# A change to a kernel

A Trainium2 kernel in raw Bass. Each change is traced through the code before it is run; then its result is given, and at the end why.

## The inputs

From the reference program:

~~~python
D_MODEL = 1024
BATCH = 1
SEQ = 256
DEPTH = 1
N_MEM = 256
GDN_HEADS = 4
GDN_DK = 128
GDN_DV = 128
GDN_CONV = 4
GDN_CHUNK = 64
DIFF_HEADS = 4
DIFF_DQK = 64
DIFF_DV = 2 * DIFF_DQK
Q_BLOCK = 128
XA_HEADS = 4
XA_DH = D_MODEL // XA_HEADS
N_EXPERTS = 32
TOP_K = 4
D_FF = D_MODEL
SWIGLU_ALPHA = 1.702
SWIGLU_LIMIT = 7.0
MOE_BLOCK = 128
LN_EPS = 1e-5
RMS_EPS = 1e-6
DEEPNORM_ALPHA = (2 * DEPTH) ** 0.25
DEEPNORM_BETA = (8 * DEPTH) ** -0.25
GDN_QK_W = GDN_HEADS * GDN_DK
GDN_V_W = GDN_HEADS * GDN_DV
DIFF_QK_W = DIFF_HEADS * 2 * DIFF_DQK
DIFF_V_W = DIFF_HEADS * DIFF_DV
MIX_WIDTH = GDN_V_W + DIFF_V_W
IN_SIZES = (GDN_QK_W, GDN_QK_W, GDN_V_W, GDN_V_W, GDN_HEADS, GDN_HEADS, DIFF_QK_W, DIFF_QK_W, DIFF_V_W)
IN_COLS = sum(IN_SIZES)
kernel_name = 'hybrid_gdn_diffattn_memxattn_moe_deepnorm'
~~~

The reference program's inputs, by name, type and shape:

~~~text
x: float32 [1, 256, 1024]
mem: float32 [1, 256, 1024]
w_in: float32 [1, 1024, 3592]
gdn_conv_w: float32 [1, 4, 1, 1536]
gdn_a_log: float32 [1, 4]
gdn_dt_bias: float32 [1, 4]
gdn_norm_w: float32 [1, 128]
diff_lq1: float32 [1, 64]
diff_lk1: float32 [1, 64]
diff_lq2: float32 [1, 64]
diff_lk2: float32 [1, 64]
diff_norm_w: float32 [1, 128]
w_out: float32 [1, 1024, 1024]
ln1_g: float32 [1, 1024]
ln1_b: float32 [1, 1024]
xa_wq: float32 [1, 1024, 1024]
xa_wk: float32 [1, 1024, 1024]
xa_wv: float32 [1, 1024, 1024]
xa_wo: float32 [1, 1024, 1024]
ln2_g: float32 [1, 1024]
ln2_b: float32 [1, 1024]
router_w: float32 [1, 1024, 32]
router_b: float32 [1, 32]
exp_w_gate: float32 [1, 32, 1024, 1024]
exp_b_gate: float32 [1, 32, 1024]
exp_w_up: float32 [1, 32, 1024, 1024]
exp_b_up: float32 [1, 32, 1024]
exp_w_down: float32 [1, 32, 1024, 1024]
exp_b_down: float32 [1, 32, 1024]
ln3_g: float32 [1, 1024]
ln3_b: float32 [1, 1024]
~~~

## The kernel

This version passes the check below. Parts that the changes do not touch are left out, as marked.

~~~python
from contextlib import ExitStack
import numpy as np
import concourse.bass as bass
from concourse import mybir
F32 = mybir.dt.float32
I32 = mybir.dt.int32
ALU = mybir.AluOpType
ACT = mybir.ActivationFunctionType
AX_X = mybir.AxisListType.X
P = 128
D_MODEL = 1024
SEQ = 256
TB = SEQ // P
KC = D_MODEL // P
HALF = D_MODEL // 2
# ... lines 16 to 28 left out
XA_SCALE = 256 ** -0.5
NEG = -3.0e38
N_EXPERTS = 32
# ... lines 32 to 38 stand in the diff
C_QK, C_VZ, C_BA, C_DQK, C_DV, IN_COLS = 0, 1024, 2048, 2056, 3080, 3592
K_ID, K_IOTA, K_UT, K_US, K_ONE, K_CM, K_SOLVE = 0, 128, 192, 320, 448, 576, 960
R_KEY, R_AT, R_KEYCOL, R_E, R_MINUS_E = 0, 32, 65, 66, 67
# ... lines 42 to 46 left out
K_END = K_RANK + N_RANK
def rank_at_position():
    heavy, light = list(range(FIRST_EXPERTS, 16)), list(range(16, N_EXPERTS))
# ... lines 50 to 59 stand in the diff
    c = np.arange(P)[None, :]
    out = np.zeros((P, K_END), np.float32)
    out[:, K_ID:K_ID + P] = r == c
# ... lines 63 to 81 left out
def unit_table():
# ... lines 83 to 92 left out
    u += [("WS", "D"), ("sc3_0", "D"), ("sc3_1", "D"), ("km2", "A"), ("aT2", "A"), ("O1", "A")]
    u += [("km3", "A"), ("aT3", "A"), ("vm0", "A"), ("OD0", "A"), ("OD1", "A"), ("vm1", "A")]
    u += [("mixT0", "A"), ("mixT1", "D"), ("mixT2", "A"), ("mixT3", "D")]
    u += [("h0", "D"), ("h1", "D"), ("h2", "D"), ("x1T0", "A"), ("x1T1", "A"), ("h3", "D"), ("x1T2", "A"), ("x1T3", "D")]
    u += [("xq0", "A"), ("xq1", "A"), ("xs0", "D"), ("xq2", "A"), ("xs1", "D"), ("xq3", "A"), ("xs2", "D")]
# ... lines 98 to 110 stand in the diff
    return UNIT_AT[name] % 8
def before_in_bank(name):
    return LAST_USE[name] if name in LAST_USE else UNITS[UNIT_AT[name] - 8][0]
def emptied(name):
    at = UNIT_AT[name]
# ... lines 116 to 125 left out
SLOTS = 6
G0, U0, G1, U1, D0, D1 = range(6)
ROLE_INPUT = ["exp_w_gate", "exp_w_up", "exp_w_gate", "exp_w_up", "exp_w_down", "exp_w_down"]
ROLE_FOLLOWS = [13, 14, 11, 12, 15, 16]
ROLE_RELEASES = [13, 13, 15, 15, 16, 17]
ROLE_SLOT = [i % SLOTS for i in ROLE_FOLLOWS]
GATE, UP, DOWN = range(3)
# ... lines 133 to 137 left out
SLOT_COLS = 4 * D_MODEL
ROLE_EARLIER = [sum(i % SLOTS == s for i in range(N_ATT)) for s in ROLE_SLOT]
def trunk_kernel(nc, d, out):
    ctx = ExitStack()
    with ctx:
        def sb(name, cols, dt=F32, rows=P):
            return ctx.enter_context(nc.sbuf_tensor(name, [rows, cols], dt))
        def sem(name):
            return ctx.enter_context(nc.semaphore(name))
# ... lines 147 to 156 left out
        main = sb("main", sum(cols for _, cols in main_cols))
        region, start = {}, {}
        for name, cols in main_cols:
            start[name] = sum(region[n].shape[1] for n in region)
            region[name] = main[:, start[name]:start[name] + cols]
        (ring, conv_out, sz, memT_mem, mem_mem, dqk, dv, lt_mem, km, vm, kv_mem, xT_mem, ln_mem, m1_mem, at_mem, x_sb,
         tail_mem, conv_in) = (region[n] for n, _ in main_cols)
        odd_slot = {G0: start["conv_out"], U0: start["dqk"], G1: start["memT_mem"], U1: start["km"],
                    D0: start["kv_mem"], D1: start["ln_mem"]}
        def weights_at(role, odd):
# ... lines 167 to 173 stand in the diff
        xT = xT_mem[:, :].rearrange("p (k t) -> p k t", k=KC)
        mem3 = mem_mem[:, :].rearrange("p (b n) -> p b n", b=TB)
        memT = memT_mem[:, :].rearrange("p (k t) -> p k t", k=KC)
        cin = conv_in[:, :].rearrange("p (c t) -> p c t", c=CONV_CHUNKS)
        cout = conv_out[:, :].rearrange("p (c t) -> p c t", c=CONV_CHUNKS)
        qn, kn, vT = cout[:, 0:4, :], cout[:, 4:8, :], cout[:, 8:12, :]
        def pairs(mem, at, n=PAIRS):
# ... lines 181 to 201 left out
        ident = kst[:, K_ID:K_ID + P]
        upper = kst[:, K_UT:K_UT + P]
        strict = kst[:, K_US:K_US + P]
        ones = kst[:, K_ONE:K_ONE + P]
        causal = kst[:, K_CM:K_CM + 3 * P]
        iota = kst[:, K_IOTA:K_IOTA + TABLE]
# ... lines 208 to 213 left out
        products = conv_out[:, 1024:1280]
        diag, diag_X, diag_XT = (conv_out[:, 256 * i:256 * (i + 1)].rearrange("p (g c) -> p g c", g=PAIRS) for i in (5, 6, 7))
        ln_g, ln_b = ln_mem[:, 0:D_MODEL], ln_mem[:, D_MODEL:2 * D_MODEL]
        ln3_at = weights_at(G0, False)
        ln3_g, ln3_b = ring[:, ln3_at:ln3_at + D_MODEL], ring[:, ln3_at + D_MODEL:ln3_at + 2 * D_MODEL]
        at = [0]
# ... lines 220 to 230 left out
        begs = take(8)
# ... lines 232 to 242 left out
        mv_fin = [mv, take(2)]
        rstd_fin = [rstd, take(1)]
# ... lines 245 to 248 left out
        nblk, cumc = take(2), take(2)
        filling, own_key, rank, position = (take(1)[0:N_EXPERTS, :] for _ in range(4))
# ... lines 251 to 255 left out
        M, G, pos = (take(64) for _ in range(3))
# ... lines 257 to 271 left out
        erow = conv_in[0:1, 576:576 + 2 * TABLE]
        keys, at_rank, through_position, at_position = (
            conv_in[0:N_EXPERTS, at:at + n] for at, n in ((704, 32), (736, 32), (768, 32), (800, 33)))
        block_steps = conv_in[0:N_EXPERTS, 840:840 + SEQ // CAP - 1]
        mg, mu = (conv_in[:, 256 * i:256 * (i + 1)].rearrange("p (j f s) -> p j f s", j=4, f=2) for i in (4, 5))
        router_w = conv_in[:, 2048:2048 + KC * N_EXPERTS]
        router_w3 = router_w.rearrange("p (k e) -> p k e", k=KC)
        biased_w3 = at_mem[:, 0:KC * N_EXPERTS].rearrange("p (k e) -> p k e", k=KC)
        router_sums = at_mem[:, 256:256 + 2 * N_EXPERTS]
        x2T = [mem.rearrange("p (k t) -> p k t", k=KC) for mem in (at_mem, m1_mem)]
# ... lines 282 to 285 left out
        gsel_rows = conv_in[:, 2816:3072].rearrange("p (b s) -> p b s", b=TB)
        y_sb = tail_mem[:, 0:512]
        ebias = tail_mem[:, 512:1024]
        hT = kst[:, K_UT:K_UT + 256].rearrange("p (j f s) -> p j f s", j=4, f=2)
        selw = kst[:, K_CM + P:K_CM + P + TB * CAP].rearrange("p (b s) -> p b s", b=TB)
# ... lines 291 to 296 stand in the diff
        def bank(name):
            return banks[bank_at(name)]
        acc = [[bank(f"acc{2 * b + h}") for h in range(2)] for b in range(TB)]
        gu_bank, xgT_bank = bank("xg0"), bank("xgT0")
        guT_bank = y_bank = bank("etab")
        xg_bank = gselT_bank = bank("cum")
        unit_filled = sem("unit_filled")
        act_emptied = sem("act_emptied")
        dve_emptied = sem("dve_emptied")
        ring_full = [sem(f"ring_full{s}") for s in range(SLOTS)]
        odd_full = [sem(f"odd_full{role}") for role in range(6)]
        even_pair = [sem(f"even_pair{i}") for i in range(3)]
        odd_pair = {i: sem(f"odd_pair{i}") for i in (UP, DOWN)}
# ... lines 310 to 316 left out
        ld_ln = sem("ld_ln")
        y_zero = sem("y_zero")
        alpha_ready = sem("alpha_ready")
# ... lines 320 to 322 left out
        gu0_used = sem("gu0_used")
# ... lines 324 to 342 left out
        a_ready = sem("a_ready")
        mix_ready = sem("mix_ready")
        ln_ready = sem("ln_ready")
# ... lines 346 to 352 stand in the diff
        tab_ready = sem("tab_ready")
        sel_ready = sem("sel_ready")
        gsel_ready = sem("gsel_ready")
        xg_done, xg_copied = sem("xg_done"), sem("xg_copied")
        xgT_done, xgT_ready = sem("xgT_done"), sem("xgT_ready")
        gu_done, gu_copied = sem("gu_done"), sem("gu_copied")
# ... lines 359 to 361 left out
        d0_used = sem("d0_used")
        last_down = [sem(f"last_down{i}") for i in range(2)]
        sum_done, mean_ready, square_done = sem("sum_done"), sem("mean_ready"), sem("square_done")
        y_done, y_copied = sem("y_done"), sem("y_copied")
# ... lines 366 to 368 left out
        def wait_emptied(eng, name):
            engine, count = emptied(name)
            eng.wait_ge(act_emptied if engine == "A" else dve_emptied, count)
        block = ctx.enter_context(nc.Block())
        @block.sync
        def _(sp):
            for h in range(2):
                sp.dma_start(x3[:, 0, h * HALF:(h + 1) * HALF], d["x"][0, 0:P, h * HALF:(h + 1) * HALF]).then_inc(ld_x[h], 16)
            for k in range(4):
                sp.dma_start(slots[0][:, k, :], d["w_in"][0, k * P:(k + 1) * P, C_QK:C_QK + 1024])\
                    .then_inc(ring_full[0] if k == 3 else ld_first[k], 16)
            def load_needed_later():
                sp.dma_start(kst[:, K_ID + P:N_CONST], d["consts"][:, K_ID + P:N_CONST]).then_inc(ld_const, 16)
                for i, name in enumerate(["diff_lq1", "diff_lk1", "diff_lq2", "diff_lk2"]):
                    sp.dma_start(lam_raw[:, 64 * i:64 * i + 64], d[name][0:1, :].partition_broadcast(P)).then_inc(ld_vec, 16)
                for dst, name in ((gnw, "gdn_norm_w"), (dnw, "diff_norm_w")):
                    sp.dma_start(dst, d[name][0:1, :].partition_broadcast(P)).then_inc(ld_vec, 16)
                sp.dma_start(ln_mem[:, 0:N_SOLVE], d["consts"][:, K_SOLVE:K_RANK]).then_inc(ld_lev, 16)
                sp.dma_start(mem3, d["mem"][0].rearrange("(b p) n -> p b n", p=P)).then_inc(ld_mem, 16)
                sp.dma_start(rb, d["router_b"][0:1, :].partition_broadcast(P)).then_inc(ld_rt, 16)
            for i, (name, col, cols, half) in enumerate(ATTENTION_LOADS):
# ... lines 390 to 393 left out
                if i >= SLOTS:
                    sp.wait_ge(ring_used, i - SLOTS + 1)
                src = d[name][0, :, col:col + cols].rearrange("(k p) n -> p k n", p=P)
                if half is None:
                    dst = slot_mem[i % SLOTS].rearrange("p (k n) -> p k n", k=KC)
                else:
                    dst, src = slots[i % SLOTS], src[:, 4 * half:4 * half + 4, :]
                sp.dma_start(dst, src).then_inc(ring_full[i % SLOTS], 16)
            def load_role(role, e, odd):
                w = d[ROLE_INPUT[role]][0].rearrange("e (p h j) n -> e h p (j n)", h=2, j=4)
                h = (0, 0, 1, 1, 0, 1)[role]
                at = weights_at(role, odd)
# ... lines 406 to 411 stand in the diff
                src = w[bass.ds(e, 1), :, :].rearrange("e p n -> p (e n)")
                sp.dma_start(main[:, at:at + 2 * SLOT_COLS], src).then_inc(odd_pair[pair] if odd else even_pair[pair], 16)
            def load_first(role):
                sp.wait_ge(ring_used, ROLE_RELEASES[role])
                load_role(role, 0, odd=False)
            sp.wait_ge(mix_ready, 4)
# ... lines 418 to 420 left out
            sp.wait_ge(unit_filled, UNIT_AT["xs3"] + 1)
            load_role(U0, 1, odd=True)
            load_first(G1)
            load_first(U1)
            sp.wait_ge(unit_filled, UNIT_AT["oT3"] + 1)
            load_role(G1, 1, odd=True)
            load_role(U1, 1, odd=True)
# ... lines 428 to 436 stand in the diff
                w = d["exp_w_down"][0].rearrange("e (p h i j) n -> e h p i (j n)", h=2, i=2, j=2)
                at = weights_at(D1, True)
                for i in range(2):
                    cols = slice(at + i * SLOT_COLS // 2, at + (i + 1) * SLOT_COLS // 2)
                    sp.dma_start(main[:, cols], w[bass.ds(e, 1), 1, :, i, :].rearrange("e p n -> p (e n)")).then_inc(last_down[i], 16)
            def expert_at(p, ahead):
                return sp.value_load(itab[0:1, bass.ds(p + (T_ORDER + ahead), 1)], min_val=0, max_val=N_EXPERTS - 1)
            def load_even(p, ahead):
                done = blocks_through(p, ahead - 2)
                e = expert_at(p, ahead)
                sp.wait_ge(gu_done, done)
                load_pair(GATE, e, odd=False)
                load_pair(UP, e, odd=False)
                sp.wait_ge(y_done, done)
                load_pair(DOWN, e, odd=False)
            def load_odd(p, ahead):
                done = blocks_through(p, ahead - 2)
                e = expert_at(p, ahead)
                sp.wait_ge(gu0_used, done)
                load_role(G0, e, odd=True)
                sp.wait_ge(gu_done, done)
                load_pair(UP, e, odd=True)
                load_role(G1, e, odd=True)
                sp.wait_ge(y_done, done)
                load_pair(DOWN, e, odd=True)
            def load_halves(p, ahead, odd, last=False):
                done = blocks_through(p, ahead - 2)
                e = expert_at(p, ahead)
                sp.wait_ge(gu0_used, done)
                load_role(G0, e, odd)
                load_role(U0, e, odd)
                sp.wait_ge(gu_done, done)
                load_role(G1, e, odd)
                load_role(U1, e, odd)
                sp.wait_ge(d0_used, done)
                load_role(D0, e, odd)
                sp.wait_ge(y_done, done)
                if last:
# ... lines 475 to 481 stand in the diff
                load_odd(pair * 2, 5)
            load_even(N_EXPERTS - 4, 2)
            load_halves(N_EXPERTS - 4, 3, odd=True, last=True)
            sp.wait_ge(gu0_used, blocks_through(N_EXPERTS - 2))
            sp.dma_start(ln3_g, d["ln3_g"][0:1, :].partition_broadcast(P)).then_inc(ld_ln, 16)
            sp.dma_start(ln3_b, d["ln3_b"][0:1, :].partition_broadcast(P)).then_inc(ld_ln, 16)
            for h in range(2):
                cols = slice(h * HALF, (h + 1) * HALF)
                sp.wait_ge(out_ready, h + 1)
                sp.dma_start(out[0, 0:P, cols], x3[:, 0, cols]).then_inc(out_stored, 16)
            sp.wait_ge(out_stored, 64)
        @block.gpsimd
        def _(pool):
# ... lines 495 to 509 left out
            pool.wait_ge(unit_filled, UNIT_AT["ktok1"] + 1)
# ... lines 511 to 525 left out
            pool.wait_ge(unit_filled, UNIT_AT["x1T3"] + 1)
            pool.wait_ge(ld_ln, 32)
            pool.tensor_tensor(x3[:, 1, :], x3[:, 1, :], ln_g, ALU.mult)
            pool.drain()
            pool.tensor_tensor(x3[:, 1, :], x3[:, 1, :], ln_b, ALU.add).then_inc(ln_ready, 1)
            root(6, rstd_fin[0])
            root(7, rstd_fin[1])
# ... lines 533 to 538 stand in the diff
                    elif position == N_EXPERTS - 1 and role == D1:
                        for i in range(2):
                            pool.wait_ge(last_down[i], 16)
                    else:
                        pool.wait_ge(odd_full[role], 16 if position == 1 else 32)
                pool.sem_inc(odd_pair[pair] if position % 2 else even_pair[pair], 16)
# ... lines 545 to 557 left out
        def _(act):
            act.dma_start(ident, d["consts"][:, K_ID:K_ID + P]).then_inc(ld_ident, 16)
            for h in range(2):
                act.dma_start(x3[:, 1, h * HALF:(h + 1) * HALF], d["x"][0, P:SEQ, h * HALF:(h + 1) * HALF]).then_inc(ld_x[2 + h], 16)
# ... lines 562 to 568 left out
            def load_gains(name):
                act.dma_start(ln_g, d[name + "_g"][0:1, :].partition_broadcast(P)).then_inc(ld_ln, 16)
                act.dma_start(ln_b, d[name + "_b"][0:1, :].partition_broadcast(P)).then_inc(ld_ln, 16)
            def filled(name):
                act.wait_ge(unit_filled, UNIT_AT[name] + 1)
                return bank(name)
            def empty(name, dst, src=None, func=ACT.Copy, **kw):
                ps = filled(name)
                act.activation(dst, ps[:, :] if src is None else src(ps), func, **kw).then_inc(act_emptied, 1)
# ... lines 578 to 718 left out
            act.wait_ge(ln_ready, 2)
# ... lines 720 to 722 left out
            for h in range(2):
                act.dma_start(y_sb[64 * h:64 * h + N_EXPERTS, :], d["exp_b_down"][0][:, h * HALF:(h + 1) * HALF]).then_inc(ld_bdown, 16)
# ... lines 725 to 734 left out
            empty_oT(1)
            empty_pT(3)
            empty_oT(2)
# ... lines 738 to 746 stand in the diff
            act.activation(expl, expl, ACT.Exp).then_inc(rt_exp, 1)
            empty("GT", gselT, lambda ps: ps[:, 0:256])
            def block_copies(n):
                act.wait_ge(gu_done, n + 1)
# ... lines 751 to 757 left out
                act.wait_ge(y_done, n + 1)
                act.activation(y_sb, y_bank[:, :], ACT.Copy).then_inc(y_copied, 1)
            act.wait_ge(tab_ready, 1)
            last_n = last_block_number(act)
            def last_copies():
                act.wait_ge(gselT_done, last_n + 2)
                act.activation(gselT, gselT_bank[:, 0:256], ACT.Copy).then_inc(gselT_ready, 1)
                act.wait_ge(gu_done, last_n + 1)
# ... lines 766 to 768 left out
                act.wait_ge(y_done, last_n + 1)
# ... lines 770 to 782 left out
            for h in range(2):
                cols = slice(h * HALF, (h + 1) * HALF)
                act.wait_ge(out_ready, h + 3)
                act.dma_start(out[0, P:SEQ, cols], x3[:, 1, cols]).then_inc(out_stored, 16)
        @block.tensor
        def _(pe):
            def begin(name):
                u = UNIT_AT[name]
                if u >= 8:
                    wait_emptied(pe, before_in_bank(name))
                return bank(name)
            def need(*names):
                for name in names:
                    wait_emptied(pe, name)
            def arrived(i):
                pe.wait_ge(ring_full[i % SLOTS], 16 * (i // SLOTS + 1))
# ... lines 799 to 821 left out
            def used_up(n, after):
                pe.wait_ge(unit_filled, UNIT_AT[after] + 1)
                pe.sem_inc(ring_used, n)
# ... lines 825 to 1037 left out
            def xq_part(i, b):
                w = through(13, 14)
                ps = bank(f"xq{i}")
                for j in range(2):
                    for k in range(KC):
# ... lines 1043 to 1048 stand in the diff
                for b in range(TB):
                    for j in range(2):
                        last = pe.matmul(ps[:, b * 256:(b + 1) * 256], dqk3[:, 2 * h + j, b * P:(b + 1) * P], km3[:, 2 * h + j, :],
                                         start=(j == 0), stop=(j == 1))
# ... lines 1053 to 1110 left out
            pe.matmul(begin("rw")[:, 0:2 * N_EXPERTS], ones, router_sums, start=True, stop=True).then_inc(unit_filled, 1)
# ... lines 1112 to 1123 left out
            wo_steps(begin("wo2"), 2, range(0, 8)).then_inc(unit_filled, 1)
# ... lines 1125 to 1128 left out
            wo_steps(begin("wo1"), 1, range(0, 8)).then_inc(unit_filled, 1)
            need("wo2")
            tokens_T("x2T", 2, x3)
            bank_wo3 = begin("wo3")
            wo_steps(bank_wo3, 3, range(0, 4))
            need("wo1")
            tokens_T("x2T", 1, x3)
# ... lines 1136 to 1192 stand in the diff
                pe.wait_ge(cnt_ready, 1)
                ps = begin("cum")
                pe.wait_ge(ld_rank, 16)
                pe.matmul(ps[0:32, 0:1], through_position, nblk[0:32, 0:1], start=True, stop=True)
                pe.matmul(ps[0:32, 1:2], at_position[:, 1:33], expert_id, start=True, stop=False)
                pe.matmul(ps[0:32, 1:2], at_position[:, 0:32], minus_id, start=False, stop=True)
                pe.matmul(ps[0:1, 32:64], nblk[0:32, 0:1], through_position, start=True, stop=True)
                pe.matmul(ps[0:1, 64:96], expert_id, at_position[:, 0:32], start=True, stop=True).then_inc(unit_filled, 1)
# ... lines 1201 to 1206 left out
            def block_table():
                pe.wait_ge(cnt_ready, 2)
                ps = begin("etab")
                pe.matmul(ps[0:1, 0:TABLE], ones[0:32, 0:1], emask, start=True, stop=True)
                pe.matmul(ps[0:1, TABLE:2 * TABLE], cumc[0:32, 1:2], emask, start=True, stop=True).then_inc(unit_filled, 1)
# ... lines 1212 to 1219 left out
            def work(n, p, odd, first=False, last_block=False):
                def arrived(role):
                    if first:
                        pe.wait_ge(ring_full[ROLE_SLOT[role]], 16 * (ROLE_EARLIER[role] + 1))
                    elif last_block:
                        if role in (G0, G1):
                            pe.wait_ge(odd_full[role], 8 * N_EXPERTS)
                        elif role != D1:
                            pe.wait_ge(odd_full[role], 32)
                    elif odd and role in (G0, G1):
                        pe.wait_ge(odd_full[role], p * 8 + 8)
                    elif role in (G0, U0, D0):
                        if odd:
                            pe.wait_ge(odd_pair[PAIR_OF[role]], p * 8 + 8)
                        else:
                            pe.wait_ge(even_pair[PAIR_OF[role]], p * 8 + 16)
                def row(role, j):
                    at = weights_at(role, odd) + j * D_MODEL
# ... lines 1238 to 1243 left out
                def gate_up(k):
                    for side, role in ((0, (G0, G1)[k // 4]), (1, (U0, U1)[k // 4])):
                        for f in range(2):
                            at = 64 * side + CAP * f
                            hidden = row(role, k % 4).rearrange("p (c g j) -> p g c j", g=2, j=4)[:, f, :, :]
                            last = pe.matmul(gu_bank[at:at + CAP, :], xg_chunk(k), hidden, start=(k == 0), stop=(k == KC - 1))
                    return last
                arrived(G0)
# ... lines 1252 to 1262 stand in the diff
                    scatter(0)
                    scatter(1)
                    next_gates()
                    stay_busy(xgT_bank, 8)
                arrived(G1)
                arrived(U1)
                for k in range(4, KC):
# ... lines 1270 to 1277 stand in the diff
                    pe.wait_ge(ld_bdown, 32)
                if not last_block:
                    pe.wait_ge(sel_ready, n + 2)
                    pe.wait_ge(gselT_ready, n + 1)
                    gather(xg_bank).then_inc(xg_done, 1)
# ... lines 1283 to 1294 left out
                def down(f, role):
                    arrived(role)
                    for pair in range(2):
                        if last_block and role == D1:
                            pe.wait_ge(last_down[pair], 16)
                        for h in range(2):
                            for odd_j in range(2):
                                at, j = 64 * h + CAP * odd_j, 2 * pair + odd_j
# ... lines 1303 to 1306 left out
                down(0, D0).then_inc(d0_used, 1)
                if not last_block:
                    next_gates()
                down(1, D1).then_inc(y_done, 1)
            need("xgT0")
            work(0, 0, odd=False, first=True)
            pe.wait_ge(tab_ready, 1)
# ... lines 1314 to 1329 left out
        def _(dve):
            tt, ts, stt = dve.tensor_tensor, dve.tensor_scalar, dve.scalar_tensor_tensor
            def filled(name):
                dve.wait_ge(unit_filled, UNIT_AT[name] + 1)
                return bank(name)
# ... lines 1335 to 1337 left out
            dve.reduce_sum(ba_pick, ident.rearrange("p (c n) -> p n c", c=4)[:, 0:8, :], AX_X).then_inc(ba_picked, 1)
            for i in (0, 2, 1, 3):
                dve.tensor_copy(xT[:, 4 * (i % 2):4 * (i % 2) + 4, (i // 2) * P:(i // 2 + 1) * P], as3(filled(f"xT{i}"), 4)).then_inc(dve_emptied, 1)
            dve.wait_ge(ba_parted, 1)
            dve.tensor_copy(ba_parts, bank("ba")[:, 0:SEQ]).then_inc(ba_copied, 1)
            ps = filled("ba")
            dve.tensor_copy(ba, ps[:, SEQ:SEQ + 16]).then_inc(dve_emptied, 1)
            dve.tensor_copy(columns, filled("columns")[:, 0:80]).then_inc(dve_emptied, 1)
# ... lines 1346 to 1353 left out
            stt(sp_b, sp_c, -1.0, sp_c, ALU.mult, ALU.max).then_inc(gate_step, 1)
# ... lines 1355 to 1367 left out
            dve.sem_inc(gate_step, 1)
# ... lines 1369 to 1497 left out
            ts(XT[0:64, :, 64:128], ps[0:64, :].rearrange("p (g s) -> p g s", g=PAIRS), -1.0, None, ALU.mult).then_inc(dve_emptied, 1)
# ... lines 1499 to 1503 left out
            def mean_square(i):
                part = rs16[:, 4 * i:4 * i + 4]
                ts(part, part, 1.0 / P, RMS_EPS, ALU.mult, ALU.add).then_inc(var_in, 1)
# ... lines 1507 to 1519 left out
            wait_emptied(dve, "U1")
            tt(vnew, u_sb[:, 4:8, :], ps, ALU.subtract).then_inc(vnew_ready, 1)
            dve.drain()
            dve.sem_inc(dve_emptied, 1)
# ... lines 1524 to 1540 left out
            def standardise(b):
# ... lines 1542 to 1545 left out
                ts(rstd, mv[:, 1:2], LN_EPS, None, ALU.add).then_inc(var_in, 1)
# ... lines 1547 to 1549 left out
            def residual(name, b, h, stats=bn3):
                part = x3[:, b, h * HALF:(h + 1) * HALF]
                stt(part, part, ALPHA, filled(name)[:, :], ALU.mult, ALU.add).then_inc(dve_emptied, 1)
                dve.drain()
                dve.bn_stats(stats[:, h, :], part)
            def empty_T(name, gains):
# ... lines 1556 to 1560 left out
                last.then_inc(dve_emptied, 1)
            for b in range(TB):
                dve.tensor_copy(xT[:, 4:8, b * P:(b + 1) * P], as3(filled(f"mixT{2 * b + 1}"), 4)).then_inc(dve_emptied, 1)
            for b in range(TB):
# ... lines 1565 to 1567 left out
                if b == 0:
                    dve.wait_ge(unit_filled, UNIT_AT["x1T1"] + 1)
                    dve.wait_ge(ld_ln, 32)
# ... lines 1571 to 1573 left out
                    tt(x3[:, 0, :], x3[:, 0, :], ln_b, ALU.add).then_inc(ln_ready, 1)
            empty_T("x1T3", (gcol1, bcol1))
            def cross_probs(h):
                dve.wait_ge(xsm_exp, 2 * h + 2)
                dve.sem_inc(dve_emptied, 1)
                dve.reciprocal(stat_r[:, 2 * h:2 * h + 2], stat_l[:, 2 * h:2 * h + 2])
                dve.drain()
                tt(xp[:, h, :, :], xp[:, h, :, :], row_b(stat_r[:, 2 * h:2 * h + 2], 2, 256), ALU.mult).then_inc(xp_ready, 1)
            for h in range(HEADS):
                if h > 0:
                    cross_probs(h - 1)
                ps = as3(filled(f"xs{h}"), 2)
                dve.reduce_max(stat_mx[:, 2 * h:2 * h + 2], ps, AX_X)
                dve.drain()
                ts(stat_nb[:, 2 * h:2 * h + 2], stat_mx[:, 2 * h:2 * h + 2], -XA_SCALE, None, ALU.mult).then_inc(xsm_in, 1)
# ... lines 1589 to 1594 stand in the diff
            tt(router_w3, router_w3, row_b(gcol2, KC, N_EXPERTS), ALU.mult)
            dve.drain()
            dve.reduce_sum(router_sums[:, 0:N_EXPERTS], router_w3.rearrange("p k e -> p e k"), AX_X)
            dve.reduce_sum(router_sums[:, N_EXPERTS:2 * N_EXPERTS], biased_w3.rearrange("p k e -> p e k"), AX_X)
            dve.drain()
            dve.sem_inc(rsum_ready, 1)
# ... lines 1601 to 1604 left out
            dve.sem_inc(dve_emptied, 1)
            bn_pair = [v.rearrange("p (a s) -> p a s", a=2) for v in bn_fin]
            l3, e3, M3, G3 = (v.rearrange("p (b n) -> p b n", b=2) for v in (logit, expl, M, G))
            def spread_of(b):
# ... lines 1609 to 1611 left out
                ts(rstd_fin[b], mv_fin[b][:, 1:2], LN_EPS, None, ALU.add).then_inc(var_in, 1)
            def choose(b):
                top = top8[:, 8 * b:8 * b + 8]
                stt(l3[:, b, :], filled(f"rt{b}")[:, 0:N_EXPERTS], rstd_fin[b], rb, ALU.mult, ALU.add).then_inc(dve_emptied, 1)
# ... lines 1616 to 1622 left out
                ts(M3[:, b, :], M3[:, b, :], NEG, None, ALU.is_equal).then_inc(chosen, 1)
# ... lines 1624 to 1626 left out
            spread_of(0)
            dve.wait_ge(ld_ln, 64)
            dve.wait_ge(var_out, 7)
# ... lines 1630 to 1654 stand in the diff
                    last = ts(selw[:, b, :], iota[:, 0:CAP], pos2[:, b, bass.ds(e, 1)], M2[:, b, bass.ds(e, 1)], ALU.is_equal, ALU.mult)
                last.then_inc(sel_ready, 1)
# ... lines 1657 to 1680 stand in the diff
            ts(through_position, iota[0:32, 0:32], position, None, ALU.is_ge)
            dve.drain()
            dve.sem_inc(cnt_ready, 1)
# ... lines 1684 to 1686 left out
            dve.sem_inc(rt_in, 1)
            ps = filled("cum")
            dve.tensor_copy(cumc[0:32, :], ps[0:32, 0:2])
            dve.tensor_copy(itab[0:1, T_CUM:T_CUM + 2 * N_EXPERTS], ps[0:1, 32:96])
            ts(itab[0:1, T_LAST:T_LAST + 1], ps[0:1, 63:64], 1.0, None, ALU.subtract)
            dve.drain()
# ... lines 1693 to 1704 stand in the diff
            dve.tensor_reduce(gsum, G3, AX_X, ALU.add)
            dve.drain()
            dve.reciprocal(gsum, gsum)
            dve.drain()
            dve.wait_ge(y_zero, 2)
            tt(gpad[:, :, :, 0:N_EXPERTS], G3.unsqueeze(2).broadcast_to([P, TB, 2, N_EXPERTS]),
               gsum.unsqueeze(2).unsqueeze(3).broadcast_to([P, TB, 2, N_EXPERTS]), ALU.mult).then_inc(route_ready, 1)
# ... lines 1712 to 1717 stand in the diff
                copy_gathered(xgT_bank).then_inc(xgT_ready, 1)
            last_n = last_block_number(dve)
            def block_vectors(n, e, last_block=False):
# ... lines 1721 to 1746 left out
                tt(hT, mu, hT, ALU.mult).then_inc(hT_ready, 1)
# ... lines 1748 to 1758 left out
            def centred(b, h, minus_mean):
                x, g, _ = halves(b, h)
                stt(x, acc[b][h][:, :], minus_mean, g, ALU.add, ALU.mult)
            def scaled(b, h):
                x, _, shift = halves(b, h)
                stt(x, x, rstd_fin[b], shift, ALU.mult, ALU.add).then_inc(out_ready, 1)
# ... lines 1765 to 1771 left out
            dve.wait_ge(ld_ln, 96)
# ... lines 1773 to 1776 left out
            ts(offset, offset, -1.0 / D_MODEL, None, ALU.mult).then_inc(mean_ready, 1)
# ... lines 1778 to 1785 left out
            ts(rstd_fin[1], rstd_fin[1], 1.0 / D_MODEL, LN_EPS, ALU.mult, ALU.add).then_inc(var_in, 1)
# ... lines 1787 to 1814 left out
~~~

## The check

Each version is built for the chip and then run in the instruction-level simulator with its race detector on. The run must end, and the outputs must be finite and agree with the reference within bounds. A version can fail by a data race, a semaphore race, a deadlock, NaN or inf, wrong values, a read of memory that it has not written, or a refusal by the build. The simulator fills memory that was never written with NaN and refuses most reads of bytes that still belong to an earlier tile. The race detector takes semaphore waits and drains, with what follows from them, as order. Queue order serves between TensorE's matmuls and transposes, except in the row-tile case below; on another engine it does not order a compute instruction's write after an earlier compute instruction's read, whatever the distance. It also counts as data races, when nothing orders them, two engines on one PSUM bank and 32-partition quadrant, reads included; two matmuls from different row tiles of one tiling mode into one bank and quadrant; and two Pool instructions in which different Q7 cores both read or both write the same 16 partitions, the cores being counted from each operand's start partition. A wait on an engine's compute instruction covers its earlier compute instructions. Most reads of SBUF or PSUM bytes last written under another tensor's name are refused, padding included.

## Change 1, to the kernel above

~~~diff
--- before.py
+++ after.py
@@ -32,7 +32,7 @@
 TOP_K = 4
 CAP = 32
 TABLE = 64
-FIRST_EXPERTS = 2
+FIRST_EXPERTS = 3
 MAX_BLOCKS = N_EXPERTS + SEQ * TOP_K // CAP
 SWIGLU_ALPHA = 1.702
 SWIGLU_LIMIT = 7.0
@@ -50,10 +50,10 @@
     last = light.pop()
     order = list(range(FIRST_EXPERTS))
     while heavy or light:
+        if heavy:
+            order.append(heavy.pop(0))
         if light:
             order.append(light.pop())
-        if heavy:
-            order.append(heavy.pop(0))
     return np.array(order + [last])
 def constants():
     r = np.arange(P)[:, None]
@@ -98,13 +98,13 @@
     u += [("xs3", "D"), ("vm2", "A"), ("bT", "A"), ("pT0", "A"), ("pT1", "A"), ("vm3", "A"), ("pT2", "A"), ("oT0", "A")]
     u += [("oT1", "A"), ("pT3", "A"), ("oT2", "A"), ("oT3", "A"), ("rw", "D")]
     u += [("wo0", "D"), ("wo2", "D"), ("x2T0", "A"), ("wo1", "D"), ("x2T2", "A"), ("x2T1", "A"), ("wo3", "D")]
-    u += [("rt0", "D"), ("x2T3", "A"), ("rt1", "D"), ("acc0", "kept"), ("pos", "D"), ("acc1", "kept"), ("xg0", "A")]
-    u += [("xgT0", "A"), ("cum", "D"), ("etab", "D"), ("acc2", "kept"), ("acc3", "kept"), ("GT", "A")]
+    u += [("rp0", "A"), ("x2T3", "A"), ("rt0", "D"), ("rp1", "A"), ("rt1", "D"), ("pos", "D"), ("counts", "D"), ("xg0", "A")]
+    u += [("xgT0", "A"), ("cum", "D"), ("etab", "D"), ("acc0", "kept"), ("acc1", "kept"), ("acc2", "kept"), ("acc3", "kept"), ("GT", "A")]
     return u
 UNITS = unit_table()
 UNIT_AT = {name: i for i, (name, _) in enumerate(UNITS)}
 N_UNITS = len(UNITS)
-LAST_USE = {"xgT0": "pos", "cum": "rt1", "etab": "x2T3", "GT": "etab", "acc2": "wo3", "acc3": "rt0"}
+LAST_USE = {"xgT0": "rp1", "cum": "counts", "etab": "pos", "GT": "etab", "acc0": "rp0", "acc1": "x2T3", "acc2": "rt0", "acc3": "rt1"}
 def bank_at(name):
     while name in LAST_USE:
         name = LAST_USE[name]
@@ -167,7 +167,7 @@
             return odd_slot[role] if odd else SLOT_AT[ROLE_SLOT[role]] * SLOT_COLS
         kst = sb("kst", N_CONST)
         small = sb("small", 704)
-        itab = sb("itab", 2 * TABLE + 2 * N_EXPERTS + 1, I32)
+        itab = sb("itab", 2 * TABLE + 2 * N_EXPERTS + 2, I32)
         slot_mem = [ring[:, SLOT_AT[s] * SLOT_COLS:(SLOT_AT[s] + 1) * SLOT_COLS] for s in range(SLOTS)]
         slots = [mem.rearrange("p (k n) -> p k n", k=4) for mem in slot_mem]
         x3 = x_sb[:, :].rearrange("p (b n) -> p b n", b=TB)
@@ -291,6 +291,10 @@
         alpha_eye = kst[:, K_CM:K_CM + P]
         bias_raw = m1_mem[0:2 * N_EXPERTS, :].rearrange("p (c j) -> p j c", j=KC)
         T_P, T_E, T_CUM, T_ORDER, T_LAST = 0, TABLE, 2 * TABLE, 2 * TABLE + N_EXPERTS, 2 * TABLE + 2 * N_EXPERTS
+        T_FIRST = T_LAST + 1
+        router_parts = conv_in[:, 256:512].rearrange("p (b t) -> p b t", b=TB)
+        router_pick = conv_in[:, 3072:3072 + N_EXPERTS]
+        spread_weight = begs[:, 0:1]
         def last_block_number(eng):
             return eng.value_load(itab[0:1, T_LAST:T_LAST + 1], min_val=N_EXPERTS - 1, max_val=MAX_BLOCKS - 1)
         banks = [ctx.enter_context(nc.psum_tensor(f"bank{i}", [P, 512], F32)) for i in range(8)]
@@ -346,7 +350,11 @@
         xsm_in, xsm_exp, xp_ready = sem("xsm_in"), sem("xsm_exp"), sem("xp_ready")
         rt_in, rt_exp = sem("rt_in"), sem("rt_exp")
         rsum_ready, chosen = sem("rsum_ready"), sem("chosen")
-        order_ready = sem("order_ready")
+        order_ready, first_ready = sem("order_ready"), sem("first_ready")
+        pick_ready, centred_ready = sem("pick_ready"), sem("centred_ready")
+        rows_used = sem("rows_used")
+        ld_d1 = [sem(f"ld_d1_{i}") for i in range(2)]
+        ld_refill = [sem(f"ld_refill{i}") for i in range(2)]
         x2T3_first = sem("x2T3_first")
         route_ready = sem("route_ready")
         cnt_ready = sem("cnt_ready")
@@ -406,6 +414,13 @@
                 dst = main[:, at:at + SLOT_COLS]
                 src = w[bass.ds(e, 1), h, :, :].rearrange("e p n -> p (e n)")
                 sp.dma_start(dst, src).then_inc(odd_full[role] if odd else ring_full[ROLE_SLOT[role]], 16)
+            def load_rows(role, e, odd, first, n, arrived):
+                w = d[ROLE_INPUT[role]][0].rearrange("e (p h j) n -> e h p (j n)", h=2, j=4)
+                h = (0, 0, 1, 1, 0, 1)[role]
+                cols = slice(first * D_MODEL, (first + n) * D_MODEL)
+                at = weights_at(role, odd) + first * D_MODEL
+                src = w[bass.ds(e, 1), h, :, cols].rearrange("e p n -> p (e n)")
+                sp.dma_start(main[:, at:at + n * D_MODEL], src).then_inc(arrived, 16)
             def load_pair(pair, e, odd):
                 w = d[ROLE_INPUT[PAIR_ROLES[pair][0]]][0].rearrange("e (p j) n -> e p (j n)", j=KC)
                 at = weights_at(PAIR_ROLES[pair][0], odd)
@@ -428,9 +443,12 @@
             load_role(D0, 1, odd=True)
             load_first(D0)
             load_first(D1)
-            sp.wait_ge(ln_ready, 5)
-            load_role(D1, 1, odd=True)
-            sp.wait_ge(order_ready, 1)
+            sp.wait_ge(unit_filled, UNIT_AT["rp1"] + 1)
+            load_rows(D1, 1, True, 2, 2, ld_d1[0])
+            sp.wait_ge(centred_ready, 3)
+            load_rows(D1, 1, True, 0, 1, ld_d1[1])
+            sp.wait_ge(ln_ready, 4)
+            load_rows(D1, 1, True, 1, 1, odd_full[D1])
             def blocks_through(p, ahead=0):
                 return sp.value_load(itab[0:1, bass.ds(p + (T_CUM + ahead), 1)], min_val=1, max_val=MAX_BLOCKS)
             def load_last_down(e):
@@ -475,7 +493,25 @@
                     load_last_down(e)
                 else:
                     load_role(D1, e, odd)
-            load_halves(0, 2, odd=False)
+            def refill_first():
+                sp.wait_ge(first_ready, 1)
+                done = sp.value_load(itab[0:1, T_FIRST:T_FIRST + 1], min_val=1, max_val=SEQ // CAP)
+                e = FIRST_EXPERTS - 1
+                sp.wait_ge(rows_used, done)
+                for i, role in enumerate((G0, U0)):
+                    load_rows(role, e, False, 0, 2, ld_refill[i])
+                sp.wait_ge(gu0_used, done)
+                for role in (G0, U0):
+                    load_rows(role, e, False, 2, 2, ring_full[ROLE_SLOT[role]])
+                sp.wait_ge(gu_done, done)
+                load_role(G1, e, odd=False)
+                load_role(U1, e, odd=False)
+                sp.wait_ge(d0_used, done)
+                load_role(D0, e, odd=False)
+                sp.wait_ge(y_done, done)
+                load_role(D1, e, odd=False)
+            refill_first()
+            sp.wait_ge(order_ready, 1)
             load_odd(0, 3)
             with sp.Fori(0, N_EXPERTS // 2 - 3) as pair:
                 load_even(pair * 2, 4)
@@ -533,6 +569,11 @@
             pool.sem_inc(y_copied, 1)
             pool.sem_inc(gselT_ready, 1)
             def pass_on(pair, position):
+                if position == 1 and pair == DOWN:
+                    pool.wait_ge(ld_d1[0], 16)
+                    pool.wait_ge(ld_d1[1], 16)
+                if position == 2 and pair != DOWN:
+                    pool.wait_ge(ld_refill[pair], 16)
                 for role in PAIR_ROLES[pair]:
                     if position % 2 == 0:
                         pool.wait_ge(ring_full[ROLE_SLOT[role]], 16 * (ROLE_EARLIER[role] + 1 + position // 2))
@@ -738,9 +779,11 @@
             empty_oT(3)
             for i in (0, 2, 1):
                 empty(f"x2T{i}", x2T[i // 2][:, 4 * (i % 2):4 * (i % 2) + 4, :], as3(4))
+            empty("rp0", router_parts[:, 0, :], lambda ps: ps[:, 0:P])
             ps = filled("x2T3")
             act.activation(x2T[1][:, 4:6, :], ps[:, 0:256].rearrange("p (k t) -> p k t", k=2), ACT.Copy).then_inc(x2T3_first, 1)
             act.activation(x2T[1][:, 6:8, :], ps[:, 256:512].rearrange("p (k t) -> p k t", k=2), ACT.Copy).then_inc(act_emptied, 1)
+            empty("rp1", router_parts[:, 1, :], lambda ps: ps[:, 0:P])
             empty("xg0", xg_sb, lambda ps: ps[:, 0:256])
             empty("xgT0", xgT, lambda ps: ps[:, 0:256].rearrange("p (v h u s) -> p v h u s", v=2, h=2, u=2))
             act.wait_ge(rt_in, 1)
@@ -1043,6 +1086,15 @@
                         last = pe.matmul(ps[:, j * SEQ + b * P:j * SEQ + (b + 1) * P], w(k)[:, (2 * i + j) * P:(2 * i + j + 1) * P],
                                          xT[:, k, b * P:(b + 1) * P], start=(k == 0), stop=(k == KC - 1))
                 return last
+            def stay_busy(ps, products):
+                for _ in range(products):
+                    pe.matmul(ps[:, 0:P], ident, ident, start=True, stop=True)
+            def gathered_shift(ps):
+                quarters = ln_b[0:1, :].rearrange("p (c h u v) -> p h u c v", h=2, u=2, v=2)
+                for h in range(2):
+                    for u in range(2):
+                        at = 64 * h + CAP * u
+                        pe.matmul(ps[at:at + CAP, 0:256], ones[0:1, 0:CAP], quarters[:, h, u, :, :], start=True, stop=False)
             def cross_scores(h):
                 need(f"xq{h}")
                 ps = begin(f"xs{h}")
@@ -1136,57 +1188,66 @@
             wo_steps(bank_wo3, 3, range(4, 8)).then_inc(unit_filled, 1)
             def route(ps, b, steps):
                 for k in steps:
-                    last = pe.matmul(ps[:, 0:N_EXPERTS], x2T[b][:, k, :], router_w3[:, k, :], start=(k == 0), stop=(k == KC - 1))
+                    c = k % 4
+                    last = pe.matmul(ps[32 * c:32 * c + 32, 0:P], router_w3[:, k, :], x2T[b][:, k, :], start=(k < 4), stop=(k >= 4))
                 return last
+            def logits(b):
+                need(f"rp{b}")
+                pe.matmul(begin(f"rt{b}")[:, 0:N_EXPERTS], router_parts[:, b, :], router_pick,
+                          start=True, stop=True).then_inc(unit_filled, 1)
             def begin_sum(i):
                 pe.matmul(begin(f"acc{i}")[:, :], alpha_eye, x3[:, i // 2, (i % 2) * HALF:(i % 2 + 1) * HALF],
                           start=True, stop=False).then_inc(unit_filled, 1)
             need("rw", "x2T1")
-            route(begin("rt0"), 0, range(0, 8)).then_inc(unit_filled, 1)
+            route(begin("rp0"), 0, range(0, 8)).then_inc(unit_filled, 1)
             used_up(1, "wo3")
+            bank_rp1 = begin("rp1")
+            need("x2T2")
+            route(bank_rp1, 1, range(0, 4))
             need("wo3")
             tokens_T("x2T", 3, x3)
-            ps = begin("rt1")
-            need("x2T2")
-            route(ps, 1, range(0, 4))
+            pe.wait_ge(pick_ready, 1)
+            logits(0)
+            stay_busy(begin("rt1"), 2)
             pe.wait_ge(x2T3_first, 1)
-            route(ps, 1, range(4, 6))
+            route(bank_rp1, 1, range(4, 6))
             need("x2T3")
-            route(ps, 1, range(6, 8)).then_inc(unit_filled, 1)
-            pe.wait_ge(alpha_ready, 1)
-            pe.wait_ge(ln_ready, 3)
-            begin_sum(0)
+            route(bank_rp1, 1, range(6, 8)).then_inc(unit_filled, 1)
+            stay_busy(bank("rt1"), 2)
+            logits(1)
+            bank_xg0 = begin("xg0")
+            pe.wait_ge(ld_ln, 64)
+            gathered_shift(bank_xg0)
+            stay_busy(begin("xgT0"), 2)
             pe.wait_ge(chosen, 1)
             ps = begin("pos")
             pe.matmul(ps[:, 0:32], strict, M[:, 0:32], start=True, stop=True)
             pe.matmul(ps[:, 32:64], ones, M[:, 0:32], start=True, stop=False)
             pe.wait_ge(chosen, 2)
-            pe.matmul(ps[:, 32:64], strict, M[:, 32:64], start=False, stop=True)
+            pe.matmul(ps[:, 32:64], strict, M[:, 32:64], start=False, stop=True).then_inc(unit_filled, 1)
+            ps = begin("counts")
             pe.matmul(ps[0:32, 64:65], M[:, 0:32], ones[:, 0:1], start=True, stop=False)
             pe.matmul(ps[0:32, 64:65], M[:, 32:64], ones[:, 0:1], start=False, stop=True)
             pe.matmul(ps[0:32, 96:128], ones[:, 0:32], M[:, 0:32], start=True, stop=False)
             pe.matmul(ps[0:32, 96:128], ones[:, 0:32], M[:, 32:64], start=False, stop=True).then_inc(unit_filled, 1)
-            begin_sum(1)
-            def stay_busy(ps, products):
-                for _ in range(products):
-                    pe.matmul(ps[:, 0:P], ident, ident, start=True, stop=True)
-            def gather(ps, normalised=None):
+            stay_busy(bank("xgT0"), 3)
+            def gather(ps, first=False):
                 for b in range(TB):
-                    if b == 1 and normalised:
-                        pe.wait_ge(ln_ready, normalised)
+                    if first:
+                        pe.wait_ge(centred_ready, 1 + 2 * b)
                     quarters = x3[:, b, :].rearrange("p (c h u v) -> p h u c v", h=2, u=2, v=2)
                     for h in range(2):
                         for u in range(2):
                             at = 64 * h + CAP * u
                             last = pe.matmul(ps[at:at + CAP, 0:256], selw[:, b, :], quarters[:, h, u, :, :],
-                                             start=(b == 0), stop=(b == 1))
+                                             start=(b == 0 and not first), stop=(b == 1))
                 return last
             def gathered_T(ps):
                 for v in range(2):
                     last = pe.transpose(ps[:, v * P:(v + 1) * P], xg_sb.rearrange("p (c v) -> p v c", v=2)[:, v, :], ident)
                 return last
             pe.wait_ge(sel_ready, 1)
-            gather(begin("xg0"), 5).then_inc(unit_filled, 1)
+            gather(bank_xg0, first=True).then_inc(unit_filled, 1)
             need("xg0")
             gathered_T(begin("xgT0")).then_inc(unit_filled, 1)
             def block_counts():
@@ -1252,11 +1313,11 @@
                 arrived(U0)
                 for k in range(4):
                     last = gate_up(k)
-                    if first and k == 0:
-                        block_counts()
+                    if k == 1:
+                        last.then_inc(rows_used, 1)
                 last.then_inc(gu0_used, 1)
                 if first:
-                    block_table()
+                    block_counts()
                 if last_block:
                     pe.wait_ge(y_copied, n + 1)
                     pe.wait_ge(gselT_ready, n + 1)
@@ -1270,8 +1331,11 @@
                     last = gate_up(k)
                 last.then_inc(gu_done, 1)
                 if first:
-                    begin_sum(2)
-                    begin_sum(3)
+                    block_table()
+                    pe.wait_ge(alpha_ready, 1)
+                    pe.wait_ge(ln_ready, 4)
+                    for i in range(4):
+                        begin_sum(i)
                     gates_T()
                     need("cum", "etab", "GT")
                     pe.sem_inc(gselT_done, 1)
@@ -1589,6 +1653,7 @@
             cross_probs(HEADS - 1)
             dve.wait_ge(ln_ready, 2)
             ts(alpha_eye, ident, ALPHA, None, ALU.mult).then_inc(alpha_ready, 1)
+            dve.reduce_sum(router_pick, ident.rearrange("p (c n) -> p n c", c=4), AX_X).then_inc(pick_ready, 1)
             dve.wait_ge(ld_rt, 32)
             tt(biased_w3, router_w3, row_b(bcol2, KC, N_EXPERTS), ALU.mult)
             dve.drain()
@@ -1630,25 +1695,20 @@
             dve.wait_ge(unit_filled, UNIT_AT["x2T1"] + 1)
             stt(x3[:, 0, :], x3[:, 0, :], mv_fin[0][:, 0:1], ln_g, ALU.subtract, ALU.mult)
             dve.drain()
-            stt(x3[:, 0, :], x3[:, 0, :], rstd_fin[0], ln_b, ALU.mult, ALU.add).then_inc(ln_ready, 1)
+            ts(x3[:, 0, :], x3[:, 0, :], rstd_fin[0], None, ALU.mult).then_inc(centred_ready, 1)
             residual("wo3", 1, 1, bn_pair[1])
             spread_of(1)
             choose(0)
-            def normalise_half(h):
+            def centre_half(h):
                 cols = slice(h * HALF, (h + 1) * HALF)
-                stt(x3[:, 1, cols], x3[:, 1, cols], mv_fin[1][:, 0:1], ln_g[:, cols], ALU.subtract, ALU.mult)
-            def finish_half(h):
-                cols = slice(h * HALF, (h + 1) * HALF)
-                stt(x3[:, 1, cols], x3[:, 1, cols], rstd_fin[1], ln_b[:, cols], ALU.mult, ALU.add).then_inc(ln_ready, 1)
-            dve.wait_ge(unit_filled, UNIT_AT["x2T3"] + 1)
-            normalise_half(0)
+                stt(x3[:, 1, cols], x3[:, 1, cols], mv_fin[1][:, 0:1], ln_g[:, cols], ALU.subtract, ALU.mult).then_inc(centred_ready, 1)
             dve.wait_ge(var_out, 8)
             choose(1)
-            normalise_half(1)
+            dve.wait_ge(unit_filled, UNIT_AT["x2T3"] + 1)
+            centre_half(0)
+            ts(spread_weight, M3[:, 1, 0:1], rstd_fin[1], None, ALU.mult)
+            centre_half(1)
             ps = filled("pos")
-            counts_ps = ps
-            dve.tensor_copy(pos, ps[:, 0:64])
-            dve.drain()
             M2, pos2, G2 = M3, pos.rearrange("p (b n) -> p b n", b=2), G3
             def select(e):
                 for b in range(TB):
@@ -1657,24 +1717,37 @@
                 dve.drain()
                 for b in range(TB):
                     ts(pos2[:, b, bass.ds(e, 1)], pos2[:, b, bass.ds(e, 1)], float(CAP), None, ALU.subtract)
-            select(0)
-            finish_half(0)
-            finish_half(1)
+            ts(selw[:, 0, :], iota[:, 0:CAP], ps[:, 0:1], M2[:, 0, 0:1], ALU.is_equal, ALU.mult)
+            ts(selw[:, 1, :], iota[:, 0:CAP], ps[:, 32:33], spread_weight, ALU.is_equal, ALU.mult).then_inc(sel_ready, 1)
+            counts_ps = filled("counts")
+            ts(filling, counts_ps[0:32, 64:65], 1.0 / CAP, None, ALU.mult)
+            dve.tensor_copy(pos, ps[:, 0:64]).then_inc(dve_emptied, 1)
+            dve.drain()
+            ts(block_steps, iota[0:32, 1:SEQ // CAP], filling, None, ALU.is_lt)
+            for b in range(TB):
+                ts(pos2[:, b, 0:1], pos2[:, b, 0:1], float(CAP), None, ALU.subtract)
+            dve.drain()
+            dve.reduce_sum(nblk[0:32, 0:1], block_steps, AX_X)
+            dve.drain()
+            ts(nblk[0:32, 0:1], nblk[0:32, 0:1], 1.0, None, ALU.add)
+            dve.drain()
+            dve.tensor_copy(itab[0:1, T_FIRST:T_FIRST + 1], nblk[0:1, 0:1])
+            dve.drain()
+            dve.sem_inc(first_ready, 1)
+            dve.wait_ge(unit_filled, UNIT_AT["xg0"] + 1)
+            tt(x3[:, 0, :], x3[:, 0, :], ln_b, ALU.add).then_inc(ln_ready, 1)
+            stt(x3[:, 1, :], x3[:, 1, :], rstd_fin[1], ln_b, ALU.mult, ALU.add).then_inc(ln_ready, 1)
             dve.wait_ge(ld_rank, 16)
             stt(keys, counts_ps[0:32, 96:128], 64.0, key_row, ALU.mult, ALU.add)
             stt(own_key, counts_ps[0:32, 64:65], 64.0, key_col, ALU.mult, ALU.add)
-            ts(filling, counts_ps[0:32, 64:65], 1.0 / CAP, None, ALU.mult)
             dve.drain()
             dve.sem_inc(dve_emptied, 1)
             ts(keys, keys, own_key, None, ALU.is_gt)
-            ts(block_steps, iota[0:32, 1:SEQ // CAP], filling, None, ALU.is_lt)
             dve.drain()
             dve.reduce_sum(rank, keys, AX_X)
-            dve.reduce_sum(nblk[0:32, 0:1], block_steps, AX_X)
             dve.drain()
             stt(at_rank, rank_at[:, 0:32], rank, iota[0:32, 0:32], ALU.is_equal, ALU.mult)
             ts(at_position, rank_at, rank, None, ALU.is_equal)
-            ts(nblk[0:32, 0:1], nblk[0:32, 0:1], 1.0, None, ALU.add)
             dve.drain()
             dve.reduce_sum(position, at_rank, AX_X)
             dve.drain()
@@ -1693,12 +1766,6 @@
             dve.sem_inc(dve_emptied, 1)
             dve.sem_inc(order_ready, 1)
             ts(emask, iota[0:32, :], cumc[0:32, 0:1], None, ALU.is_ge).then_inc(cnt_ready, 1)
-            ps = filled("etab")
-            ts(erow, ps[0:1, 0:2 * TABLE], float(N_EXPERTS - 1), None, ALU.min).then_inc(dve_emptied, 1)
-            dve.drain()
-            dve.tensor_copy(itab[0:1, T_P:T_P + 2 * TABLE], erow)
-            dve.drain()
-            dve.sem_inc(tab_ready, 1)
             dve.wait_ge(rt_exp, 1)
             tt(G, expl, M, ALU.mult)
             dve.drain()
@@ -1712,6 +1779,12 @@
             dve.drain()
             tt(G3, G3, gsum.unsqueeze(2).broadcast_to([P, 2, 32]), ALU.mult)
             dve.drain()
+            ps = filled("etab")
+            ts(erow, ps[0:1, 0:2 * TABLE], float(N_EXPERTS - 1), None, ALU.min).then_inc(dve_emptied, 1)
+            dve.drain()
+            dve.tensor_copy(itab[0:1, T_P:T_P + 2 * TABLE], erow)
+            dve.drain()
+            dve.sem_inc(tab_ready, 1)
             def copy_gathered(ps):
                 return dve.tensor_copy(xgT, ps[:, 0:256].rearrange("p (v h u s) -> p v h u s", v=2, h=2, u=2))
             def copy_xgT():
~~~

### Trace

1. Hunks in order.
- `FIRST_EXPERTS` 2 to 3; heavy is now appended before light.
- Unit table: new units `rp0`, `rp1`, `counts`; the `acc` units move behind `etab`; new `LAST_USE`.
- `itab` +1 column; `T_FIRST`; `router_parts` = conv_in 256:512; `router_pick` = conv_in 3072:3104; `spread_weight` = `begs[:, 0:1]`.
- New semaphores `first_ready`, `pick_ready`, `centred_ready`, `rows_used`, `ld_d1`, `ld_refill`.
- SP: `load_rows`, D1 in three pieces, `refill_first` replaces `load_halves(0, 2)`.
- Pool: two extra wait groups in `pass_on`.
- ACT: empties `rp0`, `rp1`.
- PE: `gathered_shift`, column-tiled `route`, `logits`, filler products, sums begun later.
- DVE: pick matrix, norm 2 split, first selection direct from PSUM, early block count, table copy later.

2. Expert order. Three fixed, 13 heavy, 16 light less one popped: 3+13+15+1 = 32. The key constants that rank experts are left out, so their use of `FIRST_EXPERTS` is not printed. Position 2 is expert 2 if they follow it, matching `e = FIRST_EXPERTS - 1`.

3. Banks. Let rp0 be unit R. Then x2T3 R+1, rt0 R+2, rp1 R+3, rt1 R+4, pos R+5, counts R+6, xg0 R+7. Aliases: acc0 R, acc1 R+1, acc2 R+2, acc3 R+4, xgT0 R+3, cum R+6, etab and GT R+5. gu R+7, xgT R+3, y R+5, xg_bank R+6, sums R, R+1, R+2, R+4. All eight are distinct.

4. Is the filling order the table order? PE: rp0, x2T3, rt0, rp1, rt1, pos, counts, xg0, xgT0, cum (`block_counts`), etab, four sums, GT. It matches. ACT empties x2T1, rp0, x2T3, rp1, xg0, xgT0, GT; DVE empties wo3, rt0, rt1, pos, counts, cum, etab. Both match the letters. Closed.

5. Router. `route` writes `ps[32 * c:32 * c + 32, 0:P]`; k=0..3 start in quadrants 0..3, k=4..7 add. The Trainium skill's PSUM page gives a zero region of bank times written quadrants, so the starts do not disturb each other. `router_pick[p, n]` sums ident over c, hence 1 where p % 32 = n. `router_parts` transposed times the pick gives the four-part sum per token. PE waits `pick_ready` and `need("rp0")`. Conv_in holds 12 chunks; with three columns of history each that is 3108, and 3104 fits; its width line is left out.

6. Filler. `begin("rt1")` waits wo1; DVE reads rt1 only after `logits(1)`, behind both fillers on PE. `begin("xgT0")` waits rp1 emptied. The last three products precede the transposes of xgT0. No reader shares a bank with them.

7. First gather. Four K=1 products put `ln_b` in all four quadrants with start, stop false; `ld_ln` 64 is awaited. Gather then adds with start false for b=0 and b=1. The K=1 and K=128 products are not two row tiles of one mode. Each filled slot holds one token, so it gets x + shift. Empty slots get the shift instead of 0: finite, provided their gates are zero. x3[:,0] is already scaled; x3[:,1] is only centred, and `spread_weight` = M times rstd supplies the scale. The sum is right.
Does the gate matrix of block 0 reuse `selw`, now carrying rstd? Its lines (1721 to 1746) are left out; this cannot be settled.

8. x3 hazards. x3[:,0] is centred after x2T1 filled; x3[:,1] after x2T3 filled. Gather waits `centred_ready` 1 and 3: scaled block 0 gives 1, the halves give 2 and 3. The shift is added after `unit_filled` xg0, so PE's reads are over. `ln_ready` goes 2, 3, 4, and `begin_sum` waits 4.

9. DVE read after write. `choose(1)` writes M3, then `centre_half(0)`, then `ts(spread_weight, M3[:, 1, 0:1], ...)`. Is a drain between? None is printed; the three lines after choose's M3 write are left out. Then spread_weight is written, `centre_half(1)` follows, a wait on pos, `selw[:, 0]`, and only then `selw[:, 1]` reads it. The wait on pos follows `chosen` 2, not the spread_weight write. The skill's VectorE page says that one intervening DVE instruction removes the measured stale read; here one 512-wide operation separates the first pair and two operations the second. The check denies queue order "whatever the distance" to a write after a read, which is not this case. On silicon the values are right; whether the detector accepts the distance stays the main doubt.

10. Other DVE work. The pos copy and `filling` are followed by a drain; `block_steps`, the sum, +1 and the itab copy have drains between. `selw` reads pos from PSUM before `pos` is emptied, and the increment on the copy covers those reads. Counts has its own bank, so PE writing counts meets no read of pos. PE may take R+6 again only after both `keys` and `own_key` are drained.

11. D1 pieces. ln_mem starts the odd D1 slot: row 0 is ln_g, row 1 ln_b, rows 2 and 3 the x2T memories. Rows 2 and 3 go after rp1 filled, PE's last x2T read. Row 0 goes after `centred_ready` 3, the last ln_g read. Row 1 goes after `ln_ready` 4, past the last DVE read and past xg0, hence past `gathered_shift`. Pool waits `ld_d1` 0, 1 and odd_full 16: all three pieces.

12. Refill. Say expert 0 has 2 blocks: T_FIRST = 2. SP waits `rows_used` 2, raised after k=1 of block 1, so rows 0 and 1 of G0/U0 are free; rows 2 and 3 wait gu0_used 2; G1/U1 gu_done 2; D0 d0_used 2; D1 y_done 2. Ring_full gets one 16 per role, as before, and Pool additionally waits `ld_refill` for GATE and UP at position 2. With one block the same counts are 1. Each new load semaphore has one DMA in flight.

13. Deadlock? SP needs `first_ready`, which DVE gives after counts, before waiting xg0. PE needs cnt_ready 1 for cum, 2 for etab; DVE gives 2 after cum. DVE computes gates, raises route_ready, then waits etab, which PE fills before gates_T. GT waits etab emptied; DVE's copy needs nothing later from PE. `tab_ready` follows. `order_ready` comes before that and SP takes it after the refill, whose counts come from PE blocks on experts 0's resident weights. No cycle.

14. Weighing. Banks, counts and DMA releases close. What remains is the undrained read of M3 and spread_weight (step 9), and the unseen gate product (step 7). The riskiest new access is the early overwrite of G0/U0 rows, closed by `sp.wait_ge(rows_used, done)`. The likeliest forecast is a pass, with a race on the spread weight as the chief alternative.

Verdict before the run: it passes the check (chance of passing: 66 in 100).

### Result

The version failed with a data race.

~~~text
RaceCondition: Single-core race (core 0)
READ(small) without proper synchronization with prior op WRITE(small) which is DVE instruction #321, but this READ is only synchronized with DVE instructions through #320.
Prior Instruction I-2916 : DVE TensorScalarPtr out=[dt.float32@small_set+485:[[704, 128], [1, 32]]] in=[dt.float32@small_set+485:[[704, 128], [1, 32]], -300000000000000000000000000000000000000] op0=AluOpType.is_equal reverse0=False op1=AluOpType.bypass reverse1=False apply_transpose=False is_tensor_scalar_addr=False is_scalar_tensor_tensor=False is_tensor_tensor_scan=False negate_second_output=False  update:S[chosen]++1
Current Instruction I-2919 : DVE TensorScalarPtr out=[dt.float32@small_set+128:[[704, 128], [1, 1]]] in=[dt.float32@small_set+485:[[704, 128], [1, 1]], dt.float32@small_set+258:[[704, 128], [1, 1]]] op0=AluOpType.mult reverse0=False op1=AluOpType.bypass reverse1=False apply_transpose=False is_tensor_scalar_addr=False is_scalar_tensor_tensor=False is_tensor_tensor_scan=False negate_second_output=False 
~~~

## Trying a fix

Step 9 found this. I-2916, DVE #321, is `choose(1)` writing M at small+485; I-2919 is the `spread_weight` product reading it, covered only through #320. Nothing orders the later read of `spread_weight` by `selw[:, 1, :]` either. A drain is needed before each reader.

~~~diff
--- before.py
+++ after.py
@@ -1707,6 +1707,8 @@
             dve.wait_ge(unit_filled, UNIT_AT["x2T3"] + 1)
             centre_half(0)
+            dve.drain()
             ts(spread_weight, M3[:, 1, 0:1], rstd_fin[1], None, ALU.mult)
             centre_half(1)
+            dve.drain()
             ps = filled("pos")
             M2, pos2, G2 = M3, pos.rearrange("p (b n) -> p b n", b=2), G3
~~~

The first drain completes the M write before its product; the second completes `spread_weight` before `selw[:, 1, :]` reads it. Neither changes a semaphore count, a space total or another engine's wait. The remaining risk is a fault behind the race: if the left-out gate code multiplies block 0's `selw` by the gates, rstd enters twice and values go wrong. That keeps the forecast moderate. Chance of passing: 72 in 100.

The patched version passed the check.

The run confirms that the two drains close the race and that the values agree, though the patched version was not run on a chip. No run tested either drain alone. "A drain is needed before each reader" is too strong: for the first reader, a wait for `chosen` 2 would also order the M write. The forecast's doubt about block 0's `selw` guessed at left-out lines, and no wrong value showed.

## Why change 1 failed

The deciding rule is the check's: waits and drains make order on DVE. Before the change, `select(0)` read M only after `filled("pos")`, whose matmuls had waited for `chosen` 2.

Likely only the checker objects: the Trainium skill's VectorE page measured that one intervening DVE operation removes the stale read, and each pair has at least one. That is a measurement, not a guarantee.

The trace in hindsight. Step 9 went wrong. It found both pairs, then weighed them by the chip measurement about one intervening operation and left the question about the detector open as a doubt. It rightly called the check's words on a write after a read another case, but left open that distance might serve a read after a write. Its "On silicon the values are right" also says more than that measurement can bear. The check credits waits and drains; among compute instructions it gives queue order only between TensorE's matmuls and transposes, except in the row-tile case.

The three lines after `choose`'s M3 write are not printed, but the second pair is wholly visible, and step 9 itself noted that the `pos` wait rests on `chosen` 2 and does not cover the `spread_weight` write. That alone called for a forecast of failure by a data race. Step 14 then ranked a known missing order below a pass.

No step compared the moved read of `M3` with its place in the passing kernel, behind `filled("pos")`. In the patched version each of the two reads has its own drain.

To carry over. When a change adds a read of a DVE result on DVE, or moves one earlier, look between that exact write and the read for a drain, or for a wait that counts an increment made by that write, by a later compute instruction of DVE, or by another engine after it had waited for one of these. A wait that merely stands between the two in the code is not enough. The VectorE page's finding about an intervening operation bears on stale data on the chip and does not give the detector its order.
